# A change to a kernel

A Trainium2 kernel in Tile. Each change is traced through the code before it is run; then its result is given, and at the end why.

## The inputs

From the reference program:

~~~python
D_MODEL = 1024
BATCH = 1
SEQ = 256
DEPTH = 1
DEC_BATCH = 1
DEC_SEQ = 1024
PAST_LEN = 256
GRID_W = 64
MIX_WIDTH = D_MODEL
CONV_WIDTH = MIX_WIDTH // 2
SSD_WIDTH = MIX_WIDTH - CONV_WIDTH
SSD_HEAD_DIM = 64
SSD_HEADS = SSD_WIDTH // SSD_HEAD_DIM
SSD_GROUPS = 2
HEADS_PER_GROUP = SSD_HEADS // SSD_GROUPS
D_STATE = 128
CHUNK = 128
KSIZE = 3
D_FF = 2816
N_MOD = 6
EPS = 1e-6
SSD_CONV_CH = SSD_WIDTH + 2 * SSD_GROUPS * D_STATE
D_IN_PROJ = 3 * CONV_WIDTH + 2 * SSD_WIDTH + 2 * SSD_GROUPS * D_STATE + 2 * SSD_HEADS
kernel_name = "hybrid_shortconv_ssd_convffn_diffusion_step"
_drawn_inputs = setup_inputs
def setup_inputs(seed: int = 0) -> dict:
    key = jax.random.key(seed)
    ks = jax.random.split(key, 32)
    f32 = jnp.float32
    nrm = lambda k, shp, s: jax.random.normal(k, shp, f32) * s
    dt0 = jnp.exp(jax.random.uniform(ks[14], (DEPTH, 2, SSD_HEADS), f32, np.log(1e-3), np.log(1e-1)))
    return {
        "x_prompt": nrm(ks[0], (BATCH, SEQ, D_MODEL), 1.0),
        "x_sample": nrm(ks[1], (DEC_BATCH, DEC_SEQ, D_MODEL), 1.0),
        "state_ssd_fwd": nrm(ks[2], (DEC_BATCH, DEPTH, SSD_HEADS, SSD_HEAD_DIM, D_STATE), 0.5),
        "state_ssd_bwd": nrm(ks[3], (DEC_BATCH, DEPTH, SSD_HEADS, SSD_HEAD_DIM, D_STATE), 0.5),
        "c": nrm(ks[4], (DEC_BATCH, D_MODEL), 1.0),
        "c_ctx": nrm(ks[5], (D_MODEL,), 1.0),
        "g_norm1": 1.0 + nrm(ks[6], (DEPTH, D_MODEL), 0.02),
        "g_norm2": 1.0 + nrm(ks[7], (DEPTH, D_MODEL), 0.02),
        "w_ada": nrm(ks[8], (DEPTH, D_MODEL, N_MOD * D_MODEL), 0.5 * D_MODEL ** -0.5),
        "b_ada": nrm(ks[9], (DEPTH, N_MOD * D_MODEL), 0.02),
        "w_in": nrm(ks[10], (DEPTH, D_MODEL, D_IN_PROJ), D_MODEL ** -0.5),
        "w_conv_short": nrm(ks[11], (DEPTH, KSIZE, CONV_WIDTH), KSIZE ** -0.5),
        "w_conv_ssd": nrm(ks[12], (DEPTH, KSIZE, SSD_CONV_CH), KSIZE ** -0.5),
        "b_conv_ssd": nrm(ks[13], (DEPTH, SSD_CONV_CH), 0.02),
        "dt_bias": jnp.log(jnp.expm1(dt0)),
        "a_log": jnp.log(jax.random.uniform(ks[15], (DEPTH, 2, SSD_HEADS), f32, 1.0, 16.0)),
        "d_skip": 1.0 + nrm(ks[16], (DEPTH, SSD_HEADS), 0.1),
        "g_ssd_norm": 1.0 + nrm(ks[17], (DEPTH, SSD_WIDTH), 0.02),
        "w_out": nrm(ks[18], (DEPTH, MIX_WIDTH, D_MODEL), MIX_WIDTH ** -0.5),
        "w_up": nrm(ks[19], (DEPTH, D_MODEL, 2 * D_FF), D_MODEL ** -0.5),
        "w_ffn_conv": nrm(ks[20], (DEPTH, KSIZE, KSIZE, 2 * D_FF), KSIZE ** -1.0),
        "b_ffn_conv": nrm(ks[21], (DEPTH, 2 * D_FF), 0.02),
        "w_down": nrm(ks[22], (DEPTH, D_FF, D_MODEL), D_FF ** -0.5),
        "g_final": 1.0 + nrm(ks[23], (D_MODEL,), 0.02),
    }
def setup_inputs(seed=0):
    import zlib
    import numpy as np
    out = dict(_drawn_inputs(seed))
    spreads = {}
    factors = {'g_norm2': 8.0, 'd_skip': 3.871, 'g_ssd_norm': 8.0, 'b_ffn_conv': 8.0, 'g_final': 2.9}
    for name, (base, spread) in spreads.items():
        noise = np.random.default_rng([zlib.crc32(name.encode()), seed]).standard_normal(out[name].shape)
        drawn = base * np.exp(spread * noise) if base else spread * noise
        out[name] = __import__('jax').numpy.asarray(drawn.astype(out[name].dtype))
    for name, factor in factors.items():
        out[name] = (out[name] * factor).astype(out[name].dtype)
    return out
~~~

## The kernel

This version passes the check below.

~~~python
import numpy as np
import concourse.bass as bass
import concourse.tile as tile
from concourse import mybir
F32 = mybir.dt.float32
F32R = mybir.dt.float32r
AF = mybir.ActivationFunctionType
ALU = mybir.AluOpType
PSUM = bass.MemoryType.PSUM
DRAM = bass.MemoryType.DRAM
P = 128
D = 1024
KT = D // P
TP, TS = 256, 1024
TT = TP + TS
L = 128
NH = 8
HD = 64
N_IN = 24
N_FF = 22
GW = 64
EPS = 1e-6
TA = TP + 7 * GW
TB = TT - TA
OA = TP + 6 * GW
OB = TT - OA
GROUPS = [4, 4, 4, 4, 3, 3]
_SM = [("g1", 8), ("g2", 8), ("gf", 8), ("wcs", 12), ("wcx", 24), ("bcx", 8), ("dsk", 4),
       ("gsd", 4), ("wff", 44 * 9), ("bff", 44), ("bada", 48), ("cc", 16)]
def _sm_offsets():
    out, o = {}, 0
    for n, w in _SM:
        out[n] = (o, o + w)
        o += w
    return out, o
SMO, SMW = _sm_offsets()
class Norm:
    pass
def body(nc, tc, A):
    cnt = [0]
    def T(pool, shape, tag, bufs, dt=F32):
        cnt[0] += 1
        return pool.tile(list(shape), dt, tag=tag, bufs=bufs, name=f"{tag}_{cnt[0]}")
    def open_pool(name, side="left", **kw):
        g = tc.tile_pool(name=name, bufs=1, side=side, **kw)
        return g, g.__enter__()
    def close_pool(g):
        g.__exit__(None, None, None)
    act = nc.scalar.activation
    V = nc.vector
    dma = nc.sync.dma_start
    def tt(out, a, b, op, eng=None):
        (eng or V).tensor_tensor(out=out, in0=a, in1=b, op=op)
    def stt(out, a, s, b, op0, op1):
        V.scalar_tensor_tensor(out=out, in0=a, scalar=s, in1=b, op0=op0, op1=op1)
    def ts(out, a, s1, s2, op0, op1):
        V.tensor_scalar(out=out, in0=a, scalar1=s1, scalar2=s2, op0=op0, op1=op1)
    g_dr, dr = open_pool("dr", space=DRAM)
    g_con, con = open_pool("con")
    g_wst, wst = open_pool("wst")
    sm = T(con, [P, SMW], "sm", 1)
    wff0, wff1 = SMO["wff"]
    dma(sm[:, wff1:], A["sm"][:, wff1:])
    dma(sm[:, 0:wff0], A["sm"][:, 0:wff0])
    def smv(n):
        a, b = SMO[n]
        return sm[:, a:b]
    cst = T(con, [P, 128 + 40], "cst", 1)
    dma(cst, A["cst"][:, : 128 + 40])
    ident = cst[:, 0:128]
    sel = cst[:, 128:168]
    rows = T(con, [40, 2], "rows", 1)
    dma(rows, A["rows"])
    ones = T(con, [P, P], "ones", 1)
    V.memset(ones, 1.0)
    epsc = T(con, [P, 1], "epsc", 1)
    V.memset(epsc, EPS)
    arow = T(con, [40, 1], "arow", 1)
    act(arow, rows[:, 0:1], AF.Exp)
    ts(arow, arow, -1.0, None, ALU.mult, ALU.bypass)
    sc = T(con, [P, KT, 32], "sc", 1)
    V.memset(sc, 0.0)
    act(sc[:, :, 0:2], smv("cc").rearrange("p (k v) -> p k v", v=2), AF.Silu)
    mod = T(con, [P, 48, 2], "mod", 1)
    aff = T(con, [P, 2, KT, 2], "aff", 1)
    g_hs, hsp = open_pool("hsp", side="right")
    g_cv, cv = open_pool("cv", side="right")
    g_xy, xy = open_pool("xy", side="right")
    g_sd, sd = open_pool("sd")
    g_nrm, nrm = open_pool("nrm")
    g_ps, ps = open_pool("ps1", space=PSUM)
    def pacc():
        return T(ps, [P, 1024], "acc", 2)
    def pst():
        return T(ps, [P, 512], "yp", 1)
    def psa():
        return T(ps, [P, 512], "sa", 3)
    def wload(src, lo_eng):
        raw = T(wst, [P, KT, P], "raw", 2)
        dma(raw, src)
        hi = T(wst, [P, KT, P], "whi", 3, F32R)
        act(hi, raw, AF.Copy)
        lo = T(wst, [P, KT, P], "wlo", 3, F32R)
        tt(lo, raw, hi.bitcast(F32), ALU.subtract, lo_eng)
        return hi, lo
    def mm3(outs, wh, wl, n):
        for k in range(n):
            for o, rh, rl in outs:
                nc.tensor.matmul(o, wh[:, k, :], rh(k), start=k == 0, stop=False)
            for o, rh, rl in outs:
                nc.tensor.matmul(o, wh[:, k, :], rl(k), start=False, stop=False)
            for o, rh, rl in outs:
                nc.tensor.matmul(o, wl[:, k, :], rh(k), start=False, stop=k == n - 1)
    def ada(cc, wt):
        pt = [psa(), psa()]
        for k in range(KT):
            w = wt()
            dma(w, A["w_ada"][k * P:(k + 1) * P, cc * 1024:(cc + 1) * 1024])
            q = 32 * (k % 4)
            for i in range(2):
                nc.tensor.matmul(pt[i][q:q + 32, :], sc[:, k, :], w[:, i * 512:(i + 1) * 512],
                                 start=k < 4, stop=k >= 4, skip_group_check=True,
                                 tile_position=(0, q))
        for i in range(2):
            s = T(cv, [P, 1024], "cv", 4)
            act(s[:, 0:512], pt[i], AF.Copy)
            tp = psa()
            for b in range(4):
                nc.tensor.transpose(tp[:, b * P:(b + 1) * P], s[:, b * P:(b + 1) * P], ident)
            b0 = cc * 8 + i * 4
            V.tensor_reduce(out=mod[:, b0:b0 + 4, :],
                            in_=tp.rearrange("p (b g v) -> p b v g", b=4, g=4)[:, :, 0:2, :],
                            axis=mybir.AxisListType.X, op=ALU.add)
            tt(mod[:, b0:b0 + 4, :], mod[:, b0:b0 + 4, :],
               smv("bada")[:, b0:b0 + 4].unsqueeze(2).broadcast_to([P, 4, 2]), ALU.add)
    def make_aff(i, blk, g):
        stt(aff[:, i], mod[:, blk * 8:(blk + 1) * 8, :], 1.0,
            smv(g).unsqueeze(2).broadcast_to([P, KT, 2]), ALU.add, ALU.mult)
    def col(blk, k, v):
        return mod[:, blk * 8 + k, v:v + 1]
    def after(a, b):
        tc.add_manual_dep(a.ins, b.ins.name, mybir.DependencyInfo(
            mybir.DependencyClass.NoSync, mybir.DependencyReason.DATA), reason="table order")
    def lnexp_table(prev):
        t = nc.scalar.preload_act_table_set("natural_log_exp_and_others")
        after(t, prev)
        return t
    def rstd(out, acc_ap, n, psf, width, prev):
        tab = lnexp_table(prev)
        for a in range(0, n, 512):
            b = min(n, a + 512)
            pp = psf()
            nc.tensor.matmul(pp[:, 0:b - a], ones, acc_ap[:, a:b], start=True, stop=True)
            ln = act(out[:, a:b], pp[:, 0:b - a], AF.Ln, scale=1.0 / width, bias=epsc)
            after(ln, tab)
        act(out, out, AF.Exp, scale=-0.5)
    xT = A["xT"]
    xp = [T(cv, [P, 4, TP], "xl", 2) for _ in range(2)]
    for q in range(2):
        dma(xp[q], xT[:, 4 * q:4 * q + 4, 0:TP])
    accp = T(cv, [P, 4, TP], "cv", 4)
    sqp = T(cv, [P, 4, TP], "cv", 4)
    act(accp, xp[0], AF.Square)
    sq = act(sqp, xp[1], AF.Square)
    tt(accp, accp, sqp, ALU.add)
    tt(accp[:, 0:2], accp[:, 0:2], accp[:, 2:4], ALU.add)
    tt(accp[:, 0], accp[:, 0], accp[:, 1], ALU.add)
    rp = T(cv, [P, TP], "cv", 4)
    rstd(rp, accp[:, 0], TP, pst, D, sq)
    for q in range(2):
        tt(xp[q], xp[q], rp.unsqueeze(1).broadcast_to([P, 4, TP]), ALU.mult)
    for i in range(2):
        ada(i, lambda: T(hsp, [P, 1024], "h", 16))
    make_aff(0, 1, "g1")
    wdt = T(sd, [P, KT, 32], "wdt", 1)
    dma(wdt, A["w_dt"])
    def dtmm(pd, k, h, n):
        q = 32 * (k % 4)
        for a in range(0, n, 512):
            b = min(n, a + 512)
            nc.tensor.matmul(pd[a // 512][q:q + 32, 0:b - a], wdt[:, k, :], h[:, a:b],
                             start=k < 4, stop=k >= 4, skip_group_check=True,
                             tile_position=(0, q))
    hp_hi = [T(sd, [P, 4, TP], "bc", 4, F32R) for _ in range(2)]
    hp_lo = [T(sd, [P, 4, TP], "bc", 4, F32R) for _ in range(2)]
    pd_p = [psa()]
    for q in range(2):
        for i in range(4):
            k = 4 * q + i
            act(hp_hi[q][:, i], xp[q][:, i], AF.Identity, scale=aff[:, 0, k, 0:1], bias=col(0, k, 0))
            ts(xp[q][:, i], xp[q][:, i], aff[:, 0, k, 0:1], col(0, k, 0), ALU.mult, ALU.add)
        tt(hp_lo[q], xp[q], hp_hi[q].bitcast(F32), ALU.subtract)
        for i in range(4):
            dtmm(pd_p, 4 * q + i, xp[q][:, i], TP)
    def norm1_sample():
        acc = T(cv, [P, TS], "cv", 4)
        xs = [T(nrm, [P, TS], "x", 8) for _ in range(KT)]
        for k in range(KT):
            dma(xs[k], xT[:, k, TP:TT])
            if k == 0:
                act(acc, xs[k], AF.Square)
            else:
                q = T(cv, [P, TS], "cv", 4)
                if k % 2:
                    sq = act(q, xs[k], AF.Square)
                else:
                    tt(q, xs[k], xs[k], ALU.mult)
                tt(acc, acc, q, ALU.add)
        r = T(cv, [P, TS], "cv", 4)
        rstd(r, acc, TS, pst, D, sq)
        his, los = [], []
        pd = [psa(), psa()]
        for k in range(KT):
            x = xs[k]
            tt(x, x, r, ALU.mult)
            hi = T(hsp, [P, TS], "h", 16, F32R)
            act(hi, x, AF.Identity, scale=aff[:, 0, k, 1:2], bias=col(0, k, 1))
            ts(x, x, aff[:, 0, k, 1:2], col(0, k, 1), ALU.mult, ALU.add)
            lo = T(hsp, [P, TS], "h", 16, F32R)
            tt(lo, x, hi.bitcast(F32), ALU.subtract)
            dtmm(pd, k, x, TS)
            his.append(hi)
            los.append(lo)
        return his, los, pd
    class S:
        pass
    sets = []
    for name, t0, n, v in (("p", 0, TP, 0), ("s", TP, TS, 1)):
        s = S()
        s.name, s.t0, s.T, s.v, s.nc = name, t0, n, v, n // L
        s.chunks = [(a, min(a + 512, n)) for a in range(0, n, 512)]
        s.csd = T(dr, [2, 2, 4, n], f"csd{name}", 1)
        s.sbd = T(dr, [s.nc, P, 512], f"sbd{name}", 1)
        sets.append(s)
    SP, SS = sets
    oad = T(dr, [4, 2, P, TT], "oad", 1)
    zd = T(dr, [4, P, TT], "zd", 1)
    def proj(s, m, lo_eng):
        wh, wl = wload(A["w_in"][m], lo_eng)
        pp = pacc()
        outs = []
        for a, b in s.chunks:
            outs.append((pp[:, a:b], (lambda k, a=a, b=b: s.hi(k)[:, a:b]),
                         (lambda k, a=a, b=b: s.lo(k)[:, a:b])))
        mm3(outs, wh, wl, KT)
        return pp[:, 0:s.T]
    def conv1d_sb(out, u, w, n):
        stt(out[:, 1:n], u[:, 0:n - 1], w[0], out[:, 1:n], ALU.mult, ALU.add)
        stt(out[:, 0:n - 1], u[:, 1:n], w[2], out[:, 0:n - 1], ALU.mult, ALU.add)
    def xbc(s, i, out, lo_eng):
        pp = proj(s, 16 + i, lo_eng)
        w = [smv("wcx")[:, i * 3 + t:i * 3 + t + 1] for t in range(3)]
        act(out, pp, AF.Identity, scale=w[1], bias=smv("bcx")[:, i:i + 1])
        conv1d_sb(out, pp, w, s.T)
        if s.name == "s":
            act(out, out, AF.Silu)
    def zproj(s, j, lo_eng):
        pp = proj(s, 12 + j, lo_eng)
        z = T(cv, [P, s.T], "xl", 2)
        act(z, pp, AF.Copy)
        dma(zd[j, :, s.t0:s.t0 + s.T], z)
    def outa(s, j, lo_eng):
        n = s.T
        w = [smv("wcs")[:, j * 3 + t:j * 3 + t + 1] for t in range(3)]
        p1 = proj(s, j, lo_eng)
        u = T(cv, [P, n], "cv", 4)
        act(u, p1, AF.Copy)
        p2 = proj(s, 8 + j, lo_eng)
        tt(u, p2, u, ALU.mult)
        v = T(cv, [P, n], "cv", 4)
        act(v, u, AF.Copy, scale=w[1])
        conv1d_sb(v, u, w, n)
        p3 = proj(s, 4 + j, lo_eng)
        tt(v, p3, v, ALU.mult)
        hi = T(cv, [P, n], "xl", 2, F32R)
        act(hi, v, AF.Copy)
        lo = T(cv, [P, n], "xl", 2, F32R)
        tt(lo, v, hi.bitcast(F32), ALU.subtract)
        dma(oad[j, 0, :, s.t0:s.t0 + n], hi.bitcast(F32))
        dma(oad[j, 1, :, s.t0:s.t0 + n], lo.bitcast(F32))
    def dtstage(s, pd):
        n = s.T
        d4 = T(cv, [P, n], "cv", 4)
        for a, b in s.chunks:
            act(d4[:, a:b], pd[a // 512][:, 0:b - a], AF.Copy)
        v = T(cv, [40, n], "cv", 4)
        for a, b in s.chunks:
            p2 = psa()
            nc.tensor.matmul(p2[0:40, 0:b - a], sel, d4[:, a:b], start=True, stop=True)
            vi = act(v[:, a:b], p2[0:40, 0:b - a], AF.Identity, bias=rows[:, 1:2])
        tab = lnexp_table(vi)
        u = T(cv, [40, n], "cv", 4)
        stt(u, v, -1.0, v, ALU.mult, ALU.min)
        after(act(u, u, AF.Exp), tab)
        w = T(cv, [40, n], "cv", 4)
        V.tensor_scalar(out=w, in0=u, scalar1=1.0, scalar2=None, op0=ALU.add)
        lw = T(cv, [40, n], "cv", 4)
        act(lw, w, AF.Ln)
        stt(u, w, -1.0, u, ALU.add, ALU.subtract)
        act(w, lw, AF.Exp, scale=-1.0)
        tt(u, u, w, ALU.mult)
        tt(lw, lw, u, ALU.subtract)
        stt(v, v, 0.0, lw, ALU.max, ALU.add)
        da = u
        V.tensor_scalar(out=da, in0=v, scalar1=arow, scalar2=None, op0=ALU.mult)
        rm = w
        rm3 = rm.rearrange("p (c l) -> p c l", l=L)
        V.memset(rm, 1.0)
        V.memset(rm3[0:32, :, 0:1], 0.0)
        V.memset(rm3[32:40, :, L - 1:L], 0.0)
        cs = lw
        V.tensor_tensor_scan(out=cs, data0=rm, data1=da, initial=0.0, op0=ALU.mult, op1=ALU.add)
        V.tensor_tensor_scan(out=cs[32:40, ::-1], data0=rm[32:40, ::-1], data1=da[32:40, ::-1],
                             initial=0.0, op0=ALU.mult, op1=ALU.add)
        dma(s.csd[:, 0], cs[0:8, :])
        dma(s.csd[:, 1], cs[32:40, :])
        V.tensor_scalar(out=v, in0=v, scalar1=1e-37, scalar2=None, op0=ALU.max)
        act(v, v, AF.Ln)
        tt(v, v, cs, ALU.subtract)
        ce = T(sd, [40, s.nc], f"ce{s.name}", 1)
        cs3 = cs.rearrange("p (c l) -> p c l", l=L)
        V.tensor_copy(ce[0:32, :], cs3[0:32, :, L - 1])
        V.tensor_copy(ce[32:40, :], cs3[32:40, :, 0])
        e2 = u
        tt(e2.rearrange("p (c l) -> p c l", l=L), v.rearrange("p (c l) -> p c l", l=L),
           ce.unsqueeze(2).broadcast_to([40, s.nc, L]), ALU.add)
        act(e2, e2, AF.Exp)
        s.tok = T(sd, [P, s.nc, 2, 40], f"tok{s.name}", 1)
        for c0 in range(0, s.nc, 4):
            cn = min(4, s.nc - c0)
            tp = psa()
            for c in range(cn):
                for i, src in enumerate((v, e2)):
                    o = (c * 2 + i) * 40
                    nc.tensor.transpose(tp[:, o:o + 40], src[:, (c0 + c) * L:(c0 + c + 1) * L],
                                        ident[0:40, 0:40])
            act(s.tok[:, c0:c0 + cn].rearrange("p c i r -> p (c i r)"), tp[:, 0:cn * 80], AF.Copy)
        dg = T(cv, [40, 8, 40], "cv", 4)
        for i in range(s.nc):
            V.tensor_scalar(out=dg[:, i, :], in0=ident[0:40, 0:40], scalar1=ce[:, i:i + 1],
                            scalar2=None, op0=ALU.mult)
        pdx = psa()
        nc.tensor.matmul(pdx[:, 0:s.nc * 40], ones[0:40, :],
                         dg[:, 0:s.nc].rearrange("p c r -> p (c r)"), start=True, stop=True)
        s.dec = T(sd, [P, s.nc, 40], f"dec{s.name}", 1)
        act(s.dec.rearrange("p c r -> p (c r)"), pdx[:, 0:s.nc * 40], AF.Exp)
    sw = [None]
    def tok_major(s, c, want_raw, r0):
        cl = slice(c * L, (c + 1) * L)
        xt = psa()
        for j in range(4):
            nc.tensor.transpose(xt[:, j * P:(j + 1) * P], s.X[j][:, cl], ident)
        bt = psa()
        for g in range(2):
            nc.tensor.transpose(bt[:, g * P:(g + 1) * P], s.B[g][:, cl], ident)
        btok = T(sw[0], [P, 2, P], "btok", 2)
        act(btok.rearrange("p g n -> p (g n)"), bt[:, 0:256], AF.Copy)
        xd = T(sw[0], [P, 512], "xd", 3)
        tt(xd.rearrange("p (h q) -> p h q", q=HD), xt.rearrange("p (h q) -> p h q", q=HD),
           s.tok[:, c, 1, r0:r0 + 8].unsqueeze(2).broadcast_to([P, NH, HD]), ALU.mult)
        xtok = None
        if want_raw:
            xtok = T(sw[0], [P, 512], "xd", 3)
            act(xtok, xt, AF.Copy)
        return btok, xd, xtok
    def state_step(s, c, st, btok, xd, r0, tag):
        ad = psa()
        for g in range(2):
            nc.tensor.matmul(ad[:, g * 256:(g + 1) * 256], btok[:, g, :],
                             xd[:, g * 256:(g + 1) * 256], start=True, stop=True)
        new = T(sw[0], [P, 512], tag, 3 if tag == "sb" else 2)
        if st is None:
            act(new, ad, AF.Copy)
        else:
            tt(new.rearrange("p (h q) -> p h q", q=HD), st.rearrange("p (h q) -> p h q", q=HD),
               s.dec[:, c, r0:r0 + 8].unsqueeze(2).broadcast_to([P, NH, HD]), ALU.mult)
            tt(new, ad, new, ALU.add)
        return new
    def ssd_pass1(s):
        if s.name == "s":
            st = T(sw[0], [P, 512], "sb", 3)
            dma(st, A["st"][:, 1])
        else:
            st = None
        for c in range(s.nc - 1, -1, -1):
            if st is not None:
                dma(s.sbd[c], st)
            if c == 0 and s.name == "s":
                break
            btok, xd, _ = tok_major(s, c, False, 32)
            st = state_step(s, c, st, btok, xd, 32, "sb")
        if s.name == "p":
            dma(A["o_stb"], st)
    def ssd_pass2(s):
        if s.name == "s":
            sf = T(sw[0], [P, 512], "sfw", 2)
            dma(sf, A["st"][:, 0])
        else:
            sf = None
        for c in range(s.nc):
            cl = slice(c * L, (c + 1) * L)
            has_b = not (s.name == "p" and c == s.nc - 1)
            if has_b:
                sb = T(sw[0], [P, 512], "sb", 3)
                dma(sb, s.sbd[c])
            btok, xd, xtok = tok_major(s, c, True, 0)
            gt = psa()
            for g in range(2):
                nc.tensor.matmul(gt[:, g * P:(g + 1) * P], s.B[g][:, cl], s.C[g][:, cl],
                                 start=True, stop=True)
            yp = T(ps, [P, 4, L], "yp", 1)
            for g in range(2):
                csb = T(sw[0], [P, 8, L], "csb", 2)
                dma(csb, s.csd[g].rearrange("a h l -> (a h) l")[:, cl].unsqueeze(0)
                    .broadcast_to([P, 8, L]))
                wm = T(sw[0], [P, 8, L], "wm", 2)
                tt(wm.rearrange("p (a h) l -> p a h l", a=2), csb.rearrange("p (a h) l -> p a h l", a=2),
                   s.mask.unsqueeze(2).broadcast_to([P, 2, 4, L]), ALU.add)
                for a in range(2):
                    for h in range(4):
                        r = 32 * a + 4 * g + h
                        act(wm[:, a * 4 + h, :], wm[:, a * 4 + h, :], AF.Exp,
                            bias=s.tok[:, c, 0, r:r + 1])
                act(csb, csb, AF.Exp)
                tt(wm[:, 0:4, :], wm[:, 0:4, :], wm[:, 4:8, :], ALU.add)
                tt(wm[:, 0:4, :], gt[:, g * P:(g + 1) * P].unsqueeze(1).broadcast_to([P, 4, L]),
                   wm[:, 0:4, :], ALU.mult)
                tt(csb, csb, s.C[g][:, cl].unsqueeze(1).broadcast_to([P, 8, L]), ALU.mult)
                for hh in range(4):
                    h = 4 * g + hh
                    o = yp[64 * (h % 2):64 * (h % 2) + 64, h // 2, :]
                    mms = [(xtok, wm[:, hh, :])]
                    if sf is not None:
                        mms.append((sf, csb[:, hh, :]))
                    if has_b:
                        mms.append((sb, csb[:, 4 + hh, :]))
                    for i, (lt, rr) in enumerate(mms):
                        nc.tensor.matmul(o, lt[:, h * HD:(h + 1) * HD], rr, start=i == 0,
                                         stop=i == len(mms) - 1, tile_position=(0, 64 * (h % 2)))
            for j in range(4):
                stt(s.X[j][:, cl], s.X[j][:, cl], smv("dsk")[:, j:j + 1], yp[:, j, :],
                    ALU.mult, ALU.add)
            if c < s.nc - 1 or s.name == "p":
                sf = state_step(s, c, sf, btok, xd, 0, "sfw")
        if s.name == "p":
            dma(A["o_stf"], sf)
    PV, PG = nc.vector, nc.gpsimd
    SP.hi = lambda k: hp_hi[k // 4][:, k % 4]
    SP.lo = lambda k: hp_lo[k // 4][:, k % 4]
    xall = T(xy, [P, 4, TP], "xp", 1)
    bcall = T(sd, [P, 4, TP], "bcp", 1)
    SP.X = [xall[:, i] for i in range(4)]
    bcp = [bcall[:, i] for i in range(4)]
    SP.B, SP.C = bcp[0:2], bcp[2:4]
    for i in range(8):
        xbc(SP, i, (SP.X + bcp)[i], PG)
    hs_hi, hs_lo, pd_s = norm1_sample()
    for j in range(4):
        zproj(SP, j, PG)
    for j in range(4):
        outa(SP, j, PG)
    act(xall, xall, AF.Silu)
    act(bcall, bcall, AF.Silu)
    dtstage(SP, pd_p)
    SS.hi = lambda k: hs_hi[k]
    SS.lo = lambda k: hs_lo[k]
    dtstage(SS, pd_s)
    SS.X = [T(xy, [P, TS], "xs", 4) for _ in range(4)]
    bcs = [T(sd, [P, TS], "bc", 4) for _ in range(4)]
    SS.B, SS.C = bcs[0:2], bcs[2:4]
    for i in range(8):
        xbc(SS, i, (SS.X + bcs)[i], PV)
        if i % 2 == 1:
            ada(2 + i // 2, lambda: T(nrm, [P, 1024], "x", 8))
    make_aff(1, 4, "g2")
    close_pool(g_nrm)
    g_sw, sw[0] = open_pool("sw")
    mask = T(sw[0], [P, 2, L], "mask", 1)
    dma(mask, A["cst"][:, 168:168 + 256].rearrange("p (a l) -> p a l", a=2))
    SP.mask = SS.mask = mask
    ssd_pass1(SS)
    ssd_pass1(SP)
    ssd_pass2(SP)
    for j in range(4):
        zproj(SS, j, PG)
    ssd_pass2(SS)
    for j in range(4):
        outa(SS, j, PG)
    close_pool(g_sw)
    close_pool(g_sd)
    g_ya, ya = open_pool("ya")
    g_yb, yb = open_pool("yb")
    g_gt, gt_ = open_pool("gt")
    mya = [[T(ya, [P, TA], "ya", 8, F32R) for _ in range(2)] for _ in range(4)]
    myb = [[T(yb, [P, OB], "yb", 8, F32R) for _ in range(2)] for _ in range(4)]
    def gate(s):
        n = s.T
        acc = T(gt_, [P, n], "gq", 3)
        for j in range(4):
            z = T(gt_, [P, n], "gz", 1)
            dma(z, zd[j, :, s.t0:s.t0 + n])
            act(z, z, AF.Silu)
            tt(s.X[j], s.X[j], z, ALU.mult)
            if j == 0:
                act(acc, s.X[j], AF.Square)
            else:
                q = T(gt_, [P, n], "gq", 3)
                sq = act(q, s.X[j], AF.Square)
                tt(acc, acc, q, ALU.add)
        r = T(gt_, [P, n], "gq", 3)
        rstd(r, acc, n, pst, 512, sq)
        for j in range(4):
            y = s.X[j]
            stt(y, y, smv("gsd")[:, j:j + 1], r, ALU.mult, ALU.mult)
            parts = [(0, n, mya, s.t0)] if s.name == "p" else \
                [(0, TA - TP, mya, TP), (TA - TP, TS, myb, 0)]
            for a, b, dst, o in parts:
                hi = dst[j][0][:, o:o + b - a]
                act(hi, y[:, a:b], AF.Copy)
                tt(dst[j][1][:, o:o + b - a], y[:, a:b], hi.bitcast(F32), ALU.subtract)
    with tc.high_priority():
        gate(SP)
        gate(SS)
    close_pool(g_xy)
    close_pool(g_gt)
    close_pool(g_cv)
    close_pool(g_hs)
    close_pool(g_ps)
    g_ps, ps = open_pool("ps2", space=PSUM)
    g_oa, oa = open_pool("oa")
    g_x1, x1p = open_pool("x1")
    g_nt, nt = open_pool("nt")
    g_ob, ob = open_pool("ob", side="right")
    moa = [[T(oa, [P, TA], "oa", 8, F32R) for _ in range(2)] for _ in range(4)]
    for j in range(4):
        for i in range(2):
            dma(moa[j][i].bitcast(F32), oad[j, i, :, 0:TA])
    x1 = [T(x1p, [P, TT], "x1", 8) for _ in range(KT)]
    for k in range(KT):
        dma(x1[k], xT[:, k, :])
    mob = [[T(ob, [P, TB], "ob", 8, F32R) for _ in range(2)] for _ in range(4)]
    for j in range(4):
        for i in range(2):
            dma(mob[j][i].bitcast(F32), oad[j, i, :, TA:TT])
    def pacc2():
        return T(ps, [P, 1024], "acc", 3)
    def pdn():
        return T(ps, [P, 512], "dn", 2)
    mixa = mya + moa
    mixb = myb + mob
    PARTS_A = [(0, 0, TP, 0), (512, TP, TA, 1)]
    PARTS_B = [(256, 0, 256, 1), (512, 256, TB, 1)]
    def wout(src, parts, t0):
        for m in range(KT):
            wh, wl = wload(A["w_out"][m], PV)
            pp = pacc2()
            outs = []
            for c, a, b, v in parts:
                outs.append((pp[:, c:c + b - a],
                             (lambda k, a=a, b=b: src[k][0][:, a:b]),
                             (lambda k, a=a, b=b: src[k][1][:, a:b])))
            mm3(outs, wh, wl, KT)
            for c, a, b, v in parts:
                xx = x1[m][:, t0 + a:t0 + b]
                stt(xx, pp[:, c:c + b - a], col(2, m, v), xx, ALU.mult, ALU.add)
    def norm_stats(t0, n):
        acc = T(nt, [P, TA], "nacc", 1)[:, 0:n]
        for k in range(KT):
            if k == 0:
                act(acc, x1[k][:, t0:t0 + n], AF.Square)
            else:
                q = T(nt, [P, TA], "nq", 2)[:, 0:n]
                sq = act(q, x1[k][:, t0:t0 + n], AF.Square)
                tt(acc, acc, q, ALU.add)
        r = T(nt, [P, TA], "nr", 1)[:, 0:n]
        rstd(r, acc, n, pdn, D, sq)
        return r
    def norm2(t0, n, parts, alloc, done):
        r = norm_stats(t0, n)
        for k in range(KT):
            t = T(nt, [P, TA], "nq", 2)[:, 0:n]
            tt(t, x1[k][:, t0:t0 + n], r, ALU.mult)
            hi, lo = alloc(k, 0), alloc(k, 1)
            for c, a, b, v in parts:
                act(hi[:, a:b], t[:, a:b], AF.Identity, scale=aff[:, 1, k, v:v + 1], bias=col(3, k, v))
                ts(t[:, a:b], t[:, a:b], aff[:, 1, k, v:v + 1], col(3, k, v), ALU.mult, ALU.add)
            tt(lo, t, hi.bitcast(F32), ALU.subtract)
            done(k, hi, lo)
    wout(mixa, PARTS_A, 0)
    h2 = {}
    def alloc_a(k, i):
        return T(ya, [P, TA], "ya", 8, F32R) if k < 4 else T(oa, [P, TA], "oa", 8, F32R)
    norm2(0, TA, PARTS_A, alloc_a, lambda k, hi, lo: h2.__setitem__(k, (hi, lo)))
    wout(mixb, PARTS_B, TA)
    close_pool(g_ob)
    dma(sm[:, wff0:wff1], A["sm"][:, wff0:wff1])
    g_ff, ff = open_pool("ff")
    h2d = T(dr, [KT, 2, P, TB], "h2d", 1)
    ptd = T(dr, [2 * N_FF, P, 2 * GW], "ptd", 1)
    def norm2_b():
        def alloc(k, i):
            return T(nt, [P, TB], "nh", 2, F32R)
        def done(k, hi, lo):
            dma(h2d[k, 0], hi.bitcast(F32))
            dma(h2d[k, 1], lo.bitcast(F32))
        norm2(TA, TB, [(0, 0, TB, 1)], alloc, done)
    def up(blk, m, h2s):
        wh, wl = wload(A["w_up"][m], PG)
        pp = pacc2()
        parts = PARTS_A if blk == 0 else PARTS_B
        outs = []
        for c, a, b, v in parts:
            outs.append((pp[:, c:c + b - a], (lambda k, a=a, b=b: h2s[k][0][:, a:b]),
                         (lambda k, a=a, b=b: h2s[k][1][:, a:b])))
        mm3(outs, wh, wl, KT)
        w = [smv("wff")[:, m * 9 + t:m * 9 + t + 1] for t in range(9)]
        bias = smv("bff")[:, m:m + 1]
        cc = T(ff, [P, 768], "cc", 4)
        def tap(o, u, t):
            stt(o, u, w[t], o, ALU.mult, ALU.add)
        if blk == 0:
            up_, op_ = pp[:, 0:TP], cc[:, 0:TP]
            act(op_, up_, AF.Identity, scale=w[4], bias=bias)
            u = pp[:, 512:960].rearrange("p (r c) -> p r c", c=GW)
            o = cc[:, TP:768].rearrange("p (r c) -> p r c", c=GW)
            act(o[:, 0:7], u, AF.Identity, scale=w[4], bias=bias)
            act(o[:, 7], u[:, 6], AF.Identity, scale=w[1], bias=bias)
            tap(o[:, 1:7], u[:, 0:6], 1)
            tap(o[:, 1:8, 1:], u[:, 0:7, :GW - 1], 0)
            tap(o[:, 1:8, :GW - 1], u[:, 0:7, 1:], 2)
            tap(o[:, 0:7, 1:], u[:, :, :GW - 1], 3)
            tap(o[:, 0:7, :GW - 1], u[:, :, 1:], 5)
            tap(o[:, 0:6, 1:], u[:, 1:7, :GW - 1], 6)
            tap(o[:, 0:6], u[:, 1:7], 7)
            tap(o[:, 0:6, :GW - 1], u[:, 1:7, 1:], 8)
            tap(op_[:, 1:], up_[:, :TP - 1], 3)
            tap(op_[:, :TP - 1], up_[:, 1:], 5)
            dma(ptd[m], cc[:, OA:768])
        else:
            u = pp[:, 256:832].rearrange("p (r c) -> p r c", c=GW)
            o = cc[:, 0:OB].rearrange("p (r c) -> p r c", c=GW)
            dma(cc[:, 0:2 * GW], ptd[m])
            act(o[:, 2:10], u[:, 1:9], AF.Identity, scale=w[4], bias=bias)
            tap(o[:, 1], u[:, 0], 4)
            tap(o[:, 2:10, 1:], u[:, 0:8, :GW - 1], 0)
            tap(o[:, 2:10], u[:, 0:8], 1)
            tap(o[:, 2:10, :GW - 1], u[:, 0:8, 1:], 2)
            tap(o[:, 1:10, 1:], u[:, :, :GW - 1], 3)
            tap(o[:, 1:10, :GW - 1], u[:, :, 1:], 5)
            tap(o[:, 0:9, 1:], u[:, :, :GW - 1], 6)
            tap(o[:, 0:9], u, 7)
            tap(o[:, 0:9, :GW - 1], u[:, :, 1:], 8)
        return cc
    NO = OA
    assert OA == OB == 640
    def up_pair(blk, gi, j, h2s, between):
        cg = up(blk, j, h2s)
        between()
        cu = up(blk, N_FF + j, h2s)
        g = cg[:, 0:NO]
        act(g, g, AF.Silu)
        tt(g, g, cu[:, 0:NO], ALU.mult)
        if gi % 2 == 0:
            hi, lo = [T(yb, [P, NO], "yb", 8, F32R) for _ in range(2)]
        else:
            hi, lo = [T(ff, [P, NO], "g2", 8, F32R) for _ in range(2)]
        act(hi, g, AF.Copy)
        tt(lo, g, hi.bitcast(F32), ALU.subtract, PG)
        return hi, lo
    DPARTS = [[(0, TP, 0), (TP, NO, 1)], [(0, 320, 1), (320, NO, 1)]]
    def down(blk, gi, gs, ms):
        nj = GROUPS[gi]
        j0 = sum(GROUPS[:gi])
        t0 = 0 if blk == 0 else OA
        for m in ms:
            raw = T(ff, [P, 4, P], "draw", 2)[:, 0:nj]
            off = (j0 * KT + m * nj) * P * P
            dma(raw, A["w_down"][off:off + nj * P * P].rearrange("(p j c) -> p j c", p=P, j=nj))
            wh = T(ff, [P, 4, P], "dhi", 2, F32R)[:, 0:nj]
            act(wh, raw, AF.Copy)
            wl = T(ff, [P, 4, P], "dlo", 2, F32R)[:, 0:nj]
            tt(wl, raw, wh.bitcast(F32), ALU.subtract, PG)
            for a, b, v in DPARTS[blk]:
                o = pdn()[:, 0:b - a]
                mm3([(o, (lambda k: gs[k][0][:, a:b]), (lambda k: gs[k][1][:, a:b]))], wh, wl, nj)
                xx = x1[m][:, t0 + a:t0 + b]
                stt(xx, o, col(5, m, v), xx, ALU.mult, ALU.add)
    def final(t0, n):
        r = norm_stats(t0, n)
        for k in range(KT):
            t = T(yb, [P, NO], "yb", 8)[:, 0:n] if t0 >= OA else T(nt, [P, TA], "nq", 2)[:, 0:n]
            stt(t, x1[k][:, t0:t0 + n], smv("gf")[:, k:k + 1], r, ALU.mult, ALU.mult)
            dma(A["o_y"][k, :, t0:t0 + n], t)
    def down_last(gi, gs):
        nj = GROUPS[gi]
        j0 = sum(GROUPS[:gi])
        ws = []
        for m in range(KT):
            raw = T(ff, [P, 4, P], "draw", 2)[:, 0:nj]
            off = (j0 * KT + m * nj) * P * P
            dma(raw, A["w_down"][off:off + nj * P * P].rearrange("(p j c) -> p j c", p=P, j=nj))
            wh = T(ya, [P, nj, P], "ya", 8, F32R)
            act(wh, raw, AF.Copy)
            wl = T(oa, [P, nj, P], "oa", 8, F32R)
            tt(wl, raw, wh.bitcast(F32), ALU.subtract, PG)
            ws.append((wh, wl))
        for a, b in ((0, 384), (384, NO)):
            for m in range(KT):
                pp = pacc2()[:, 0:b - a]
                mm3([(pp, (lambda k: gs[k][0][:, a:b]), (lambda k: gs[k][1][:, a:b]))], *ws[m], nj)
                xx = x1[m][:, OA + a:OA + b]
                stt(xx, pp, col(5, m, 1), xx, ALU.mult, ALU.add)
            final(OA + a, b - a)
    for blk in range(2):
        if blk == 0:
            hh = [h2[k] for k in range(KT)]
        else:
            hh = []
            for k in range(KT):
                pr = [T(ya, [P, TA], "ya", 8, F32R) if k < 4 else T(oa, [P, TA], "oa", 8, F32R)
                      for _ in range(2)]
                for i in range(2):
                    dma(pr[i][:, 0:TB].bitcast(F32), h2d[k, i])
                hh.append(pr)
        prev = None
        for gi, nj in enumerate(GROUPS):
            cur, j0 = [], sum(GROUPS[:gi])
            late = 4 if blk == 1 and gi == len(GROUPS) - 1 else 1
            left = list(range(KT))
            def some(slot):
                if prev is not None:
                    n = -((late - KT) * max(slot - 1, 0) // (2 * nj - 1))
                    if slot == 2 * nj:
                        n = KT
                    ms = [left.pop(0) for _ in range(n - (KT - len(left)))]
                    down(blk, gi - 1, prev, ms)
            for i in range(nj):
                cur.append(up_pair(blk, gi, j0 + i, hh, lambda: some(2 * i + 1)))
                some(2 * i + 2)
            prev = cur
            if blk == 0 and gi == 1:
                norm2_b()
        if blk == 0:
            down(blk, len(GROUPS) - 1, prev, range(KT))
            final(0, OA)
        else:
            down_last(len(GROUPS) - 1, prev)
    for g in (g_ff, g_nt, g_x1, g_oa, g_yb, g_ya, g_wst, g_con, g_ps, g_dr):
        close_pool(g)
_OUT = [("o_y", (KT, P, TT)), ("o_stf", (P, 512)), ("o_stb", (P, 512))]
def _layout(inp):
    a = {k: np.ascontiguousarray(np.asarray(v)) for k, v in inp.items()}
    f = np.float32
    def chan(v):
        return v.reshape(-1, P).T
    x = np.concatenate([a["x_prompt"][0], a["x_sample"][0]], axis=0)
    out = {"xT": x.T.reshape(KT, P, TT).transpose(1, 0, 2)}
    w_in = a["w_in"][0]
    out["w_in"] = w_in[:, :N_IN * P].reshape(KT, P, N_IN, P).transpose(2, 1, 0, 3)
    w_dt = np.zeros((P, KT, 32), f)
    w_dt[:, :, 0:16] = w_in[:, N_IN * P:].reshape(KT, P, 16).transpose(1, 0, 2)
    out["w_dt"] = w_dt
    out["w_ada"] = a["w_ada"][0]
    out["w_out"] = np.roll(a["w_out"][0].reshape(KT, P, KT, P), -4, axis=0).transpose(2, 1, 0, 3)
    out["w_up"] = a["w_up"][0].reshape(KT, P, 2 * N_FF, P).transpose(2, 1, 0, 3)
    wd = a["w_down"][0].reshape(N_FF, P, KT, P)
    blocks, j0 = [], 0
    for nj in GROUPS:
        blocks.append(wd[j0:j0 + nj].transpose(2, 1, 0, 3).reshape(-1))
        j0 += nj
    out["w_down"] = np.concatenate(blocks)
    sm = {
        "g1": chan(a["g_norm1"][0]), "g2": chan(a["g_norm2"][0]), "gf": chan(a["g_final"]),
        "wcs": a["w_conv_short"][0].reshape(3, 4, P).transpose(2, 1, 0).reshape(P, 12),
        "wcx": a["w_conv_ssd"][0].reshape(3, 8, P).transpose(2, 1, 0).reshape(P, 24),
        "bcx": chan(a["b_conv_ssd"][0]),
        "dsk": chan(np.repeat(a["d_skip"][0], HD)),
        "gsd": chan(a["g_ssd_norm"][0]),
        "wff": a["w_ffn_conv"][0].reshape(9, 2 * N_FF, P).transpose(2, 1, 0).reshape(P, -1),
        "bff": chan(a["b_ffn_conv"][0]), "bada": chan(a["b_ada"][0]),
        "cc": np.stack([chan(a["c_ctx"]), chan(a["c"][0])], axis=2).reshape(P, 16),
    }
    out["sm"] = np.concatenate([sm[n] for n, _ in _SM], axis=1)
    rows = np.zeros((40, 2), f)
    for i, n in enumerate(("a_log", "dt_bias")):
        rows[0:8, i] = a[n][0, 0]
        rows[32:40, i] = a[n][0, 1]
    out["rows"] = rows
    out["st"] = np.stack([a[n][0, 0].transpose(2, 0, 1).reshape(P, 512)
                          for n in ("state_ssd_fwd", "state_ssd_bwd")], axis=1)
    cst = np.zeros((P, 128 + 40 + 256), f)
    cst[:, 0:128] = np.eye(P, dtype=f)
    for r in range(P):
        i = r % 32
        if i < 8:
            cst[r, 128 + i] = 1.0
        elif i < 16:
            cst[r, 128 + 32 + i - 8] = 1.0
    l_, s_ = np.arange(L)[None, :], np.arange(L)[:, None]
    cst[:, 168:296] = np.where(l_ >= s_, 0.0, -1e30)
    cst[:, 296:424] = np.where(l_ <= s_, 0.0, -1e30)
    out["cst"] = cst
    return {k: np.ascontiguousarray(v) for k, v in out.items()}
def kernel(**inputs):
    import concourse.bacc as _bacc
    from concourse.bass_utils import run_bass_kernel_spmd as _run
    nc = _bacc.Bacc("TRN2", target_bir_lowering=False, num_devices=1)
    lay = _layout(inputs)
    arrays, A = {}, {}
    for n, v in lay.items():
        arrays[f"in_{n}"] = v
        A[n] = nc.dram_tensor(f"in_{n}", v.shape, mybir.dt.from_np(v.dtype), kind="ExternalInput").ap()
    for n, shape in _OUT:
        A[n] = nc.dram_tensor(f"out_{n}", shape, F32, kind="ExternalOutput").ap()
    with tile.TileContext(nc) as tc:
        body(nc, tc, A)
    r = _run(nc, [arrays], core_ids=[0]).results[0]
    y = np.ascontiguousarray(r["out_o_y"].reshape(D, TT).T)
    def state(v):
        return np.ascontiguousarray(v.reshape(P, NH, HD).transpose(1, 2, 0))[None, None]
    return (y[None, :TP], y[None, TP:], state(r["out_o_stf"]), state(r["out_o_stb"]))
~~~

## The check

Each version is built for the chip and then run in the instruction-level simulator with its race detector on. The run must end, and the outputs must be finite and agree with the reference within bounds. A version can fail by a data race, a semaphore race, a deadlock, NaN or inf, wrong values, a read of memory that it has not written, or a refusal by the build. The simulator fills memory that was never written with NaN and refuses most reads of bytes that still belong to an earlier tile. Tile gives a tile its slot at its first write; tiles of one tag take their slots in the order in which the code first writes them, while other ready work may be reordered; a deadlock over slots is found when the kernel is built.

## Change 1, to the kernel above

~~~diff
--- before.py
+++ after.py
@@ -95,8 +95,9 @@
         return T(ps, [P, 512], "yp", 1)
     def psa():
         return T(ps, [P, 512], "sa", 3)
-    def wload(src, lo_eng):
-        raw = T(wst, [P, KT, P], "raw", 2)
+    def wload(src, lo_eng, raw=None):
+        if raw is None:
+            raw = T(wst, [P, KT, P], "raw", 2)
         dma(raw, src)
         hi = T(wst, [P, KT, P], "whi", 3, F32R)
         act(hi, raw, AF.Copy)
@@ -227,7 +228,7 @@
     sets = []
     for name, t0, n, v in (("p", 0, TP, 0), ("s", TP, TS, 1)):
         s = S()
-        s.name, s.t0, s.T, s.v, s.nc = name, t0, n, v, n // L
+        s.name, s.t0, s.T, s.v, s.nc, s.n = name, t0, n, v, n // L, 0
         s.chunks = [(a, min(a + 512, n)) for a in range(0, n, 512)]
         s.csd = T(dr, [2, 2, 4, n], f"csd{name}", 1)
         s.sbd = T(dr, [s.nc, P, 512], f"sbd{name}", 1)
@@ -236,7 +237,9 @@
     oad = T(dr, [4, 2, P, TT], "oad", 1)
     zd = T(dr, [4, P, TT], "zd", 1)
     def proj(s, m, lo_eng):
-        wh, wl = wload(A["w_in"][m], lo_eng)
+        s.n += 1
+        early = s.name == "p" and s.n <= 14
+        wh, wl = wload(A["w_in"][m], lo_eng, T(hsp, [P, KT, P], "h", 16) if early else None)
         pp = pacc()
         outs = []
         for a, b in s.chunks:
@@ -563,47 +566,56 @@
             for c, a, b, v in parts:
                 xx = x1[m][:, t0 + a:t0 + b]
                 stt(xx, pp[:, c:c + b - a], col(2, m, v), xx, ALU.mult, ALU.add)
-    def norm_stats(t0, n):
-        acc = T(nt, [P, TA], "nacc", 1)[:, 0:n]
-        for k in range(KT):
+    def stat_steps(t0, n, st):
+        def step(k):
+            x = x1[k][:, t0:t0 + n]
             if k == 0:
-                act(acc, x1[k][:, t0:t0 + n], AF.Square)
+                st.acc = T(nt, [P, TA], "nacc", 1)[:, 0:n]
+                act(st.acc, x, AF.Square)
             else:
                 q = T(nt, [P, TA], "nq", 2)[:, 0:n]
-                sq = act(q, x1[k][:, t0:t0 + n], AF.Square)
-                tt(acc, acc, q, ALU.add)
-        r = T(nt, [P, TA], "nr", 1)[:, 0:n]
-        rstd(r, acc, n, pdn, D, sq)
-        return r
-    def norm2(t0, n, parts, alloc, done):
-        r = norm_stats(t0, n)
-        for k in range(KT):
+                st.sq = act(q, x, AF.Square)
+                tt(st.acc, st.acc, q, ALU.add)
+        def fin():
+            st.r = T(nt, [P, TA], "nr", 1)[:, 0:n]
+            rstd(st.r, st.acc, n, pdn, D, st.sq)
+        return [lambda k=k: step(k) for k in range(KT)] + [fin]
+    def norm_stats(t0, n):
+        st = Norm()
+        for f in stat_steps(t0, n, st):
+            f()
+        return st.r
+    def norm2_steps(t0, n, parts, alloc, done):
+        st = Norm()
+        def step(k):
             t = T(nt, [P, TA], "nq", 2)[:, 0:n]
-            tt(t, x1[k][:, t0:t0 + n], r, ALU.mult)
+            tt(t, x1[k][:, t0:t0 + n], st.r, ALU.mult)
             hi, lo = alloc(k, 0), alloc(k, 1)
             for c, a, b, v in parts:
                 act(hi[:, a:b], t[:, a:b], AF.Identity, scale=aff[:, 1, k, v:v + 1], bias=col(3, k, v))
                 ts(t[:, a:b], t[:, a:b], aff[:, 1, k, v:v + 1], col(3, k, v), ALU.mult, ALU.add)
             tt(lo, t, hi.bitcast(F32), ALU.subtract)
             done(k, hi, lo)
+        return stat_steps(t0, n, st) + [lambda k=k: step(k) for k in range(KT)]
     wout(mixa, PARTS_A, 0)
     h2 = {}
     def alloc_a(k, i):
         return T(ya, [P, TA], "ya", 8, F32R) if k < 4 else T(oa, [P, TA], "oa", 8, F32R)
-    norm2(0, TA, PARTS_A, alloc_a, lambda k, hi, lo: h2.__setitem__(k, (hi, lo)))
+    for f in norm2_steps(0, TA, PARTS_A, alloc_a, lambda k, hi, lo: h2.__setitem__(k, (hi, lo))):
+        f()
     wout(mixb, PARTS_B, TA)
     close_pool(g_ob)
     dma(sm[:, wff0:wff1], A["sm"][:, wff0:wff1])
     g_ff, ff = open_pool("ff")
     h2d = T(dr, [KT, 2, P, TB], "h2d", 1)
     ptd = T(dr, [2 * N_FF, P, 2 * GW], "ptd", 1)
-    def norm2_b():
+    def norm2_b_steps():
         def alloc(k, i):
             return T(nt, [P, TB], "nh", 2, F32R)
         def done(k, hi, lo):
             dma(h2d[k, 0], hi.bitcast(F32))
             dma(h2d[k, 1], lo.bitcast(F32))
-        norm2(TA, TB, [(0, 0, TB, 1)], alloc, done)
+        return norm2_steps(TA, TB, [(0, 0, TB, 1)], alloc, done)
     def up(blk, m, h2s):
         wh, wl = wload(A["w_up"][m], PG)
         pp = pacc2()
@@ -711,6 +723,7 @@
                 xx = x1[m][:, OA + a:OA + b]
                 stt(xx, pp, col(5, m, 1), xx, ALU.mult, ALU.add)
             final(OA + a, b - a)
+    steps = norm2_b_steps()
     for blk in range(2):
         if blk == 0:
             hh = [h2[k] for k in range(KT)]
@@ -737,12 +750,15 @@
             for i in range(nj):
                 cur.append(up_pair(blk, gi, j0 + i, hh, lambda: some(2 * i + 1)))
                 some(2 * i + 2)
+                if blk == 0 and gi >= 1:
+                    for f in [steps.pop(0) for _ in range(min(2, len(steps)))]:
+                        f()
             prev = cur
-            if blk == 0 and gi == 1:
-                norm2_b()
+            if blk == 1 and gi == 1:
+                final(0, OA)
         if blk == 0:
+            assert not steps
             down(blk, len(GROUPS) - 1, prev, range(KT))
-            final(0, OA)
         else:
             down_last(len(GROUPS) - 1, prev)
     for g in (g_ff, g_nt, g_x1, g_oa, g_yb, g_ya, g_wst, g_con, g_ps, g_dr):
~~~

### Trace

1. The hunks, in order.
- a. `wload` takes an optional `raw` tile; the default stays tag "raw" in `wst`.
- b. Each set gets a counter `s.n = 0`.
- c. `proj` counts calls; for set "p", calls 1 to 14 take `raw` from `hsp`, tag "h", 16 slots, shape [P, 8, 128] F32.
- d. `norm_stats` and `norm2` become lists of closures (`stat_steps`, `norm2_steps`); tags "nacc" (1), "nq" (2), "nr" (1), PSUM "dn" (2).
- e. Block A norm2 runs its list at once; `norm2_b_steps` returns a list using "nh" (2) and `h2d`.
- f. `steps` is built before the `blk` loop.
- g. In blk 0, gi ≥ 1, two steps run after each `up_pair`; `final(0, OA)` moves to blk 1 after gi 1; `assert not steps` is added.

2. Hunks a and b. `dma(raw, src)` writes the whole tile before `act(hi, raw, AF.Copy)` and the `lo` subtract read it, whichever pool supplied it. The tile is SBUF F32, legal for the SP DMA, ScalarE and GpSimd (`lo_eng` = PG). Its size is 8·128·4 = 4096 B per partition, equal to [P, 1024] F32, so the tag does not grow. `s.n` collides with no existing attribute (`s.nc`, `s.T`), and the local `n` in `outa` is separate.

3. Hunk c: can the 16 "h" slots run out? First writes in code order:
- `ada(0)` and `ada(1)`: tiles 1 to 16, each read by two matmuls and released.
- `xbc(SP, i)`, i = 0..7: `proj` calls 1 to 8, tiles 17 to 24, each freed after its `act` and its `tt`.
- `norm1_sample`: 8 × (hi, lo) = 16 tiles, 25 to 40. These go into `his`, `los` and are read by `SS.hi`, `SS.lo` in `xbc(SS)`, `zproj(SS)` and finally `outa(SS, 3)`. They fill all 16 slots.
- `zproj(SP, 0..3)`: calls 9 to 12, tiles 41 to 44. `outa(SP, 0)`: `p1` and `p2` are calls 13 and 14, tiles 45 and 46; `p3` is call 15 and uses "raw".

Tiles 17 to 24 are harmless: tiles 33 to 40 only need the eight `xbc(SP)` splits done, and those depend on nothing later. Tile 41 is different. It is first written after tiles 25 to 40, so it needs one of them released. Every `his[k]` and `los[k]` is read in `mm3` of `outa(SS, 3)`, through `s.hi(k)` and `s.lo(k)` for k = 0..7, so the first release comes after the last sample projection.

4. Does `outa(SS, 3)` depend on tile 41? If other work could simply overtake `zproj(SP, 0)`, no cycle would form. Follow tag "whi" (3 slots). In `zproj(SP, 0)`, `act(hi, raw, AF.Copy)` is the first write of the ninth "whi" tile, and it reads tile 41. The "whi" tiles of the sample set come later in code: `xbc(SS, 0)` writes the 25th (8 + 4 + 12 = 24 prompt projections before it). Tiles of one tag are first written in code order, so the 25th cannot be written before the ninth. The cycle is:
- tile 41's `dma(raw, src)` needs an "h" slot;
- a slot needs the matmuls of all 24 sample projections, which read `wh[:, k, :]` and `wl[:, k, :]`;
- those "whi" and "wlo" tiles, numbers 25 to 48, come after number 9;
- number 9 needs tile 41 loaded.

The same holds through PSUM "acc" (`pacc`) and through "xl", where `z` of `zproj(SP, 0)` precedes the `hi`, `lo` of `outa(SS, j)`. Could tiles 41 to 46 be written ahead of tiles 25 to 40, as the count 14 seems to intend? They are declared and written after `hs_hi, hs_lo, pd_s = norm1_sample()` in the code, and the diff does not move that line. Same-tag order excludes it. The scheduler has no order that frees a slot, which is a deadlock over slots, found when the kernel is built.

5. Hunks d and e, block A. The list is 8 stat steps, `fin`, 8 norm steps, run in order: the same instructions as before. `st.acc` is set at k = 0, `st.sq` at k = 1..7, `st.r` in `fin` before any `tt(t, ..., st.r, ...)`. The `k=k` defaults bind each index. `Norm` is defined at module level. Nothing is altered here.

6. Hunks f and g, step count. `steps` has 8 + 1 + 8 = 17 entries and creates no tile until called. GROUPS gives 4 + 4 + 4 + 3 + 3 = 18 trips for gi = 1..5. Trips 1 to 4 (gi 1) pop the stat steps 0..7; trip 5 pops `fin` and norm step 0; trip 8 pops norm steps 5 and 6; trip 9 (gi 3, i 0) pops `min(2, 1)` = 1 entry. Later trips pop none, so `assert not steps` holds.

7. Do the spread steps see a changed `x1`? They read columns TA = 704 to 1280. In blk 0, `down` writes `x1[m][:, 0:640]` only (DPARTS[0], t0 = 0). The ranges are disjoint. `h2d[k, i]` is written by trip 9 and read at the start of blk 1. The "nacc", "nr", "nq" and "nh" tiles are not used by `up`, `down` or `up_pair`; `st.r` is released after norm step 7. `rstd` takes two "dn" tiles (n = 576: 512 and 64), each read at once by the Ln. On ScalarE the Ln and Exp now sit between Silu calls; the Trainium skill page "ScalarE: Activation LUTs" states that a function missing from the active set gives wrong results without a fault, and that the back end places a load before every activation that needs one. That statement covers the interleaving as far as the printed lines allow.

8. The moved `final(0, OA)`. It reads `x1[k][:, 0:640]`, last written by `down(0, 5, prev, range(KT))`. Blk 1 writes columns 640 to 1280 only. With t0 = 0 < OA, `t` comes from "nq", each tile freed by its `dma` to `o_y`. The later `final(OA + a, ...)` calls reuse "nacc" and "nr" after this one has finished reading. Values stay as before.

9. Weighing. Hunks a, b and d to g keep data and slot use sound. Hunk c asks for six "h" tiles (calls 9 to 14) while sixteen long-lived tiles hold all sixteen slots, and their release lies behind those very calls through "whi", "wlo" and "acc". This does not depend on the schedule and is met at build, before any value is computed. The remaining doubt is whether same-tag ordering could let the six loads in early; the stated order says no. The forecast is a deadlock over the "h" slots at `zproj(SP, 0)`.

Verdict before the run: it deadlocks (chance of passing: 6 in 100).

### Result

The version deadlocked.

~~~text
DeadlockException: Deadlock detected!
Tile raw_168_927 (needed by I-928, InstDMACopy from kernel.py::101) is waiting for a slot of tag 'raw' of pool 'wst' (bufs=2); all of that tag's slots are held by raw_157_856, raw_163_894.
Tile h_127_651 (needed by I-652, InstDMACopy from kernel.py::101) is waiting for a slot of tag 'h' of pool 'hsp' (bufs=16); all of that tag's slots are held by h_111_588, h_112_591, h_113_596, h_114_599, h_115_604, h_116_607, h_117_612, h_118_615, h_119_620, h_120_623, h_121_628, h_122_631, h_123_636, h_124_639, h_125_644, h_126_647.
Tile x_277_1637 (needed by I-1638, InstDMACopy from kernel.py::119) is waiting for a slot of tag 'x' of pool 'nrm' (bufs=8); all of that tag's slots are held by x_255_1467, x_256_1471, x_257_1475, x_258_1479, x_259_1483, x_260_1487, x_261_1491, x_262_1495.
If the tiles on a line above must be live at the same time, raise bufs= for their tag or give some of them another tag.
  line 831, in kernel: with tile.TileContext(nc) as tc:
~~~

## Trying a fix

Steps 3 and 4 found it: h_127_651 is tile 41, the ninth prompt load, and its sixteen holders, h_111_588 to h_126_647, are the `his` and `los` tiles. The bound 14 must stop at call 8, the last before `norm1_sample()`; reordering that call would be a larger change.

~~~diff
--- before.py
+++ after.py
@@ -239,5 +239,5 @@
     def proj(s, m, lo_eng):
         s.n += 1
-        early = s.name == "p" and s.n <= 14
+        early = s.name == "p" and s.n <= 8
         wh, wl = wload(A["w_in"][m], lo_eng, T(hsp, [P, KT, P], "h", 16) if early else None)
         pp = pacc()
~~~

With the bound at 8, the last "h" tiles are the sixteen of `norm1_sample`, so no load waits behind them; the eight early loads wait only for modulation tiles and are freed by their splits. Calls 9 to 24 return to "raw", as in the passing kernel. No space total grows. The remaining risk is a fault in the spread norm steps or the moved `final(0, OA)`, where the counts and column ranges look sound. Chance of passing: 92 in 100.

The patched version passed the check.

The run confirms that a bound of 8 removes the cycle and that the rest of change 1 passes beside it, though no hunk was tested alone; the patched version was not run on a chip. It cures the fault, not the message alone. It gives up six of the fourteen early loads. Moving the `norm1_sample()` call behind `outa(SP, 0, PG)` is another place, untested, that would keep them.

## Why change 1 failed

The deciding rule comes from the check as described: a tag's tiles are first written in code order, and each needs a free slot. A short-lived tile placed after long-lived ones that fill its tag cannot go ahead if their last readers depend on it. In the passing kernel these loads used "raw" in `wst`, whose tiles are freed after the split.

On a chip. The build stops while the instructions are being ordered, so no program exists and nothing reaches a chip.

The trace in hindsight. Steps 3 and 4 decided it, and their cycle holds. One detail in them is off: `mm3` goes through `k` in order, so `his[0]` and `los[0]` have their last reader inside the last sample projection, not after it. That projection still waits for tile 41 through "whi". The result settles the doubt of step 9: the six loads were not let in early. The table-load part of step 7 rested on the skill page's statement about the back end, not on kernel lines; the patched version keeps the spread steps and the moved `final(0, OA)`, so its pass supports steps 6 to 8 in the simulator only. The trace named no second fault, and the run showed none.

To carry over. When a change borrows slots of an existing tag for short-lived tiles, list that tag's tiles in code order and count how many are still live at each borrowed write. If long-lived tiles already fill `bufs`, check whether any of them can be released without the work that needs the borrowed tile, following data and the first-write order of other tags; if none can, the build deadlocks.
